# A change to a kernel

A Trainium2 kernel in raw Bass. Each change is traced through the code before it is run; then its result is given, and at the end why.

## The inputs

From the reference program:

~~~python
D_MODEL = 1024
BATCH = 1
SEQ = 1024
DEPTH = 1
DEC_BATCH = 8
DEC_SEQ = 8
PAST_LEN = 256
PAGE_SIZE = 128
MIX = D_MODEL
HEAD_DIM = 64
NSA_WIDTH = D_MODEL // 2
NSA_HEADS = NSA_WIDTH // HEAD_DIM
NSA_KV_HEADS = 2
NSA_GROUP = NSA_HEADS // NSA_KV_HEADS
NSA_BLOCK = 64
NSA_TOPK = 16
WINDOW = 512
N_NSA_KV = 6
DN_WIDTH = D_MODEL // 4
DN_HEADS = DN_WIDTH // HEAD_DIM
DN_DK = HEAD_DIM
DN_DV = HEAD_DIM
DN_CONV_W = 4
DN_CHUNK = 64
DN_CONV_DIM = 3 * DN_WIDTH
S5_WIDTH = D_MODEL - NSA_WIDTH - DN_WIDTH
S5_GROUP_CH = 16
S5_GROUPS = S5_WIDTH // S5_GROUP_CH
S5_STATE = 64
D_FF = 4 * D_MODEL
Q_BLOCK = 128
NORM_EPS = 1e-6
BIG = 1e9
NEG_INF = -1e30
SPLIT_WIDTHS = (NSA_WIDTH, N_NSA_KV * NSA_KV_HEADS * HEAD_DIM, NSA_HEADS * 3,
                3 * DN_WIDTH, DN_HEADS, DN_HEADS, DN_WIDTH, S5_WIDTH)
IN_WIDTH = sum(SPLIT_WIDTHS)
kernel_name = 'hymba_nsa_gdn_s5_decode_step'
~~~

The reference program's inputs, by name, type and shape:

~~~text
x_prompt: float32 [1, 1024, 1024]
x_sample: float32 [8, 8, 1024]
cache_nsa_kv: float32 [1, 20, 128, 4, 2, 64]
cache_win_kv: float32 [1, 8, 256, 2, 2, 64]
state_dn_conv: float32 [1, 8, 3, 768]
state_dn: float32 [1, 8, 4, 64, 64]
state_s5_re: float32 [1, 8, 16, 64]
state_s5_im: float32 [1, 8, 16, 64]
page_table: int32 [8, 2]
ln1: float32 [1, 1024]
ln2: float32 [1, 1024]
ln_f: float32 [1024]
w_in: float32 [1, 1024, 2592]
w_out: float32 [1, 1024, 1024]
nsa_wck: float32 [1, 2, 64]
nsa_wcv: float32 [1, 2, 64]
dn_conv_w: float32 [1, 768, 4]
dn_a_log: float32 [1, 4]
dn_dt_bias: float32 [1, 4]
dn_norm_w: float32 [1, 64]
s5_lambda_re: float32 [1, 16, 64]
s5_lambda_im: float32 [1, 16, 64]
s5_log_step: float32 [1, 16]
s5_b_re: float32 [1, 16, 64, 16]
s5_b_im: float32 [1, 16, 64, 16]
s5_c_re: float32 [1, 16, 16, 64]
s5_c_im: float32 [1, 16, 16, 64]
s5_d: float32 [1, 256]
s5_w_glu: float32 [1, 256, 256]
mlp_up: float32 [1, 1024, 4096]
mlp_down: float32 [1, 4096, 1024]
~~~

## The kernel

This version passes the check below. Parts that the changes do not touch are left out, as marked.

~~~python
from contextlib import ExitStack
import numpy as np
import concourse.bass as bass
from concourse import mybir
P = 128
F32 = mybir.dt.float32
F32R = mybir.dt.float32r
I32 = mybir.dt.int32
ALU = mybir.AluOpType
ACT = mybir.ActivationFunctionType
AX = mybir.AxisListType
D = 1024
KT = D // P
SEQ = 1024
NB, NQ = 8, 8
TOK = SEQ + NB * NQ
TILES = SEQ // P + 1
ROWS = [P] * (TILES - 1) + [NB * NQ]
TS = TILES - 1
PADT = TILES * P
GROUPS_N = [(0, 364), (364, 364), (728, 360)]
HD = 64
G, R = 2, 4
PAST = 256
PAGES = 2
# ... lines 26 to 32 left out
CONVN = PADC - 3
# ... lines 34 to 36 left out
EPS = 1e-6
# ... lines 38 to 67 left out
    sel = np.zeros((P, 2, 4, P), f)
# ... lines 69 to 88 left out
CONST_AT = {}
def constants_array():
    t = constant_tables()
    at, cols = 0, []
    for k, v in t.items():
        CONST_AT[k] = (at, v.shape[1])
# ... lines 95 to 106 left out
def norm_transpose(nc, m, name, gain, outT, source, load):
    with ExitStack() as ctx:
        sb = lambda n, s: ctx.enter_context(nc.sbuf_tensor(f"{name}_{n}", s, F32))
# ... lines 110 to 125 left out
        with nc.Block() as block:
            @block.sync
            def _(sp):
                sp.dma_start(gainT[:], gain).then_inc(gain_loaded, 16)
                if load:
                    for t in range(TILES):
                        if t >= 3:
                            sp.wait_ge(normed, t - 2)
                        src = m.x_prompt[t * P:(t + 1) * P, :] if t < TS else m.x_sample
                        sp.dma_start(x_at(t), src).then_inc(x_loaded[t % 3], 16)
# ... lines 136 to 165 left out
            def _(dve):
# ... lines 167 to 182 left out
                for t in range(TILES):
                    n = ROWS[t]
                    dve.wait_ge(squared, t + 1)
                    dve.tensor_scalar(stat[:n, 1, t:t + 1], stat[:n, 0, t:t + 1], 1.0 / D, EPS,
                                      ALU.mult, ALU.add).then_inc(var_ready, 1)
# ... lines 188 to 218 left out
def project(nc, m, name, chunks, widths, units, evacuation, feature, banks=range(8), side=None, evac=None,
            preload=None, out_by_dve=False):
# ... lines 221 to 305 left out
def token_projection(nc, m, tokens):
    stored, zeroed = m.sem("proj_stored"), m.sem("kv_zeroed")
    units = [(c, t) for c in range(TOKEN_CHUNKS) for t in range(TILES)]
    width = (KV + SMALL) // TOKEN_CHUNKS
    def evacuation(eng, scalar, u):
        c, t = units[u]
        rows = ROWS[t]
        src, dst = m.ps[:rows, u % 8, :width], tokens[:rows, t, width * c:width * (c + 1)]
        return eng.activation(dst, src, ACT.Copy) if scalar else eng.tensor_copy(dst, src)
    def stores(sp, evac):
# ... lines 316 to 325 left out
        sp.dma_start(m.win_sample[:, 0:PAST, :], m.cache_win).then_inc(stored, 16)
    def gpsimd(pool, _):
        pool.memset(m.small[64:128, TS, :], 0.0).then_inc(zeroed, 1)
    project(nc, m, "kvp", m.w_in[FEAT:], [width] * TOKEN_CHUNKS, units, evacuation, False, side={"stores": stores, "gpsimd": gpsimd},
            preload=m.token_raw)
def query_projection(nc, m):
    with ExitStack() as ctx:
        units = [(c, n) for c in range(4) for n in range(3)]
        convw = ctx.enter_context(nc.sbuf_tensor("convw", [P, 6, 4], F32))
        conv = m.mixT[:, 0:6, :]
        loaded, tap, conv_made, silu_made = (m.sem(f"conv_{n}") for n in ("loaded", "tap", "made", "silu"))
        def evacuation(eng, scalar, u):
            c, n = units[u]
            o, w = GROUPS_N[n]
            src, dst = m.ps[:, u % 8, :w], m.qT[:, c, o:o + w]
# ... lines 341 to 347 left out
        def vector(dve, u):
# ... lines 349 to 353 left out
            for j in range(4):
                src, w = m.dnx[:, f, j:j + CONVN], convw[:, f, j:j + 1]
                if j == 0:
                    dve.tensor_scalar(conv[:, f, :CONVN], src, w, None, ALU.mult).then_inc(tap, 1)
# ... lines 358 to 362 left out
        def silu(act, f):
            act.wait_ge(conv_made, f + 1)
            act.activation(conv[:, f, :SEQ], conv[:, f, :SEQ], ACT.Silu).then_inc(silu_made, 1)
            act.activation(m.convs[:, f].rearrange("p (b q) -> p b q", b=NB),
                           conv[:, f, 3 + SEQ:].rearrange("p (b s) -> p b s", b=NB)[:, :, :NQ],
                           ACT.Silu).then_inc(silu_made, 1)
# ... lines 369 to 375 left out
def feature_and_s5(nc, m):
    with ExitStack() as ctx:
        convbuf = ctx.enter_context(nc.sbuf_tensor("convbuf", [P, 6, NB, 3], F32))
        stored, conv_in, conv_put = m.sem("proj_stored"), m.sem("conv_in"), m.sem("conv_put")
        units = [(c, n) for c in range(8) for n in range(3)]
# ... lines 381 to 383 left out
        def evacuation(eng, scalar, u):
            c, n = units[u]
            o, w = GROUPS_N[n]
            src = m.ps[:, banks[u % 3], :w]
# ... lines 388 to 391 left out
            else:
                dst, part = m.dnx[:, c - 2, 3 + o:3 + SEQ], src[:, :SEQ - o]
# ... lines 394 to 398 left out
                src = src[:, SEQ - o:].rearrange("p (b s) -> p b s", b=NB)
            return eng.activation(dst, src, ACT.Copy) if scalar else eng.tensor_copy(dst, src)
        def stores(sp, evac):
# ... lines 402 to 404 left out
            sp.dma_start(m.conv_prompt, m.dnx[:, :, SEQ:SEQ + 3]).then_inc(stored, 16)
# ... lines 406 to 424 left out
class S5:
# ... lines 426 to 428 left out
    LR, LI, LS = range(3)
    (DT, MAG, TH, K, RS, RC, COS, SIN, AR, AI, DEN, FR, FI, T0, T1, T2) = range(16)
    def __init__(self, nc, m, stack, u_out):
        self.m, self.u_out = m, u_out
        M = self.M
        sb = lambda n, s: stack.enter_context(nc.sbuf_tensor(f"s5_{n}", s, F32))
        flat = m.mixT[:].rearrange("p k n -> p (k n)")
# ... lines 436 to 467 left out
    def load(self, pool):
        m = self.m
        at, w = CONST_AT["notfirst"]
        for dst, src in ((self.par[:], m.a["s5_par"]), (self.bpad, m.a["s5_b"]), (self.cpad[:], m.a["s5_c"]),
                         (self.dvec[:], m.a["s5_d"]), (self.h0[:], m.a["s5_h0"]), (self.wglu[:], m.a["w_glu"]),
                         (self.notfirst[:], m.const[:, at:at + w])):
            pool.dma_start(dst, src).then_inc(self.loaded, 16)
# ... lines 475 to 479 left out
    def pool(self, pool):
        bu, rot, rot_p, at = self.bu, self.rot, self.rot_p, self.shape
        pool.wait_ge(self.trig, 3)
        for c in range(self.CH):
# ... lines 484 to 486 left out
            for ri in range(2):
                pool.tensor_tensor(at(rot_p[:, ri], c), at(bu[:, ri], c), self.phase(1 - ri, c), ALU.mult).then_inc(self.pin, 1)
            pool.wait_ge(self.scanned, c + 1)
            for ri in range(2):
                pool.tensor_tensor(at(rot_p[:, ri], c), at(rot[:, ri], c), self.phase(1 - ri, c), ALU.mult).then_inc(self.pout, 1)
    def scalar(self, act, u):
# ... lines 493 to 497 left out
        if u == 1:
            act.wait_ge(self.e2, 1)
            act.activation(v[:, self.MAG], v[:, self.T0], ACT.Exp).then_inc(self.e1, 1)
# ... lines 501 to 556 left out
    def angles(self, dve):
        v, par, tt, link = self.v, self.par, dve.tensor_tensor, self.link
        DT, TH, K, RS, RC, T0, T1, T2 = (self.DT, self.TH, self.K, self.RS, self.RC, self.T0, self.T1, self.T2)
        dve.wait_ge(self.e1, 1)
        tt(v[:, T0], par[:, self.LR], v[:, DT], ALU.mult).then_inc(self.e2, 1)
# ... lines 562 to 575 left out
        dve.tensor_scalar(v[:, RC], v[:, T1], pi, -pi, ALU.min, ALU.max).then_inc(self.trig_in, 1)
    def over(self, c, n):
        return self.v[:, c].unsqueeze(2).to_broadcast([P, self.M, n])
    def input_matrix(self, dve):
        v, par, tt, link, h, rot = self.v, self.par, dve.tensor_tensor, self.link, self.h, self.rot
        LR, LI, AR, AI, DEN, FR, FI, T0, T1 = (self.LR, self.LI, self.AR, self.AI, self.DEN, self.FR, self.FI, self.T0, self.T1)
# ... lines 582 to 604 left out
        v, tt, link, h, cs, bu, magp = self.v, dve.tensor_tensor, self.link, self.h, self.cs, self.bu, self.magp
# ... lines 606 to 627 left out
    def y_out_of(self, dve, c):
        m, n = self.m, self.W[c]
        dve.wait_ge(self.yprod, c + 1)
        for ct in range(2):
            dve.scalar_tensor_tensor(m.mixT[:, 6 + ct, c * P:c * P + n], m.uT[:, ct, c * P:c * P + n], self.dvec[:, ct:ct + 1],
                                     m.ps[:, 4, ct * P:ct * P + n], ALU.mult, ALU.add).then_inc(self.y_out, 1)
    def chunk(self, dve, c):
        tt, link, n = dve.tensor_tensor, self.link, self.W[c]
        bu, rot, rot_p, h, at = self.bu, self.rot, self.rot_p, self.h, self.shape
# ... lines 637 to 664 left out
        tt(h[:, 1, :, :n], rot_p[:, 0, :, :n], rot_p[:, 1, :, :n], ALU.add).then_inc(self.h_ready, 1)
# ... lines 666 to 716 left out
def delta_net(nc, m):
    with ExitStack() as ctx:
        sb = lambda n, s: ctx.enter_context(nc.sbuf_tensor(f"dn_{n}", s, F32))
        sem = lambda n: m.sem(f"dn_{n}")
        H = 4
        NT = TILES
        flat_hT = m.mixT[:].rearrange("p k n -> p (k n)")
# ... lines 724 to 726 left out
        alog, dtb, normw = sb("alog", [P, H]), sb("dtb", [P, H]), sb("normw", [P, HD])
        minus_half = sb("minus_half", [P, NT * H])
        gate = sb("gate", [P, 12, NT, H])
        X, GG, BETA, GC, GL, NGC, EGC, EGL, EDEC, T0, T1, T2 = range(12)
        gm = sb("gm", [64, NB, H])
        egl_s = sb("egl_s", [P, NB, H])
        o_all = sb("o", [P, NT, 256])
# ... lines 734 to 745 left out
        S = sb("S", [P, 2, P])
# ... lines 747 to 749 left out
        vec, vec_pool, vec_act = sem("vec"), sem("vec_pool"), sem("vec_act")
# ... lines 751 to 759 left out
        vprod, v_ready, oprod, o_out, sprod, s_ready = (sem(n) for n in ("vprod", "v_ready", "oprod", "o_out", "sprod", "s_ready"))
        s_zero, stored, s_in = sem("s_zero"), sem("stored"), sem("s_in")
        osq, orn, fin, fturn, fout, zsilu = (sem(n) for n in ("osq", "orn", "fin", "fturn", "fout", "zsilu"))
        masked, ss_ready = sem("masked"), sem("ss_ready")
        Ss = flat_hT[:, :NB * 2 * P].rearrange("p (b c n) -> p b c n", b=NB, c=2)
        seq_col = flat_hT[:, NB * 2 * P:NB * 2 * P + CONST_AT["seq_col"][1]]
# ... lines 766 to 793 left out
        with nc.Block() as block:
            @block.sync
            def _(sp):
                sp.dma_start(alog[:], m.a_log).then_inc(params, 16)
                sp.dma_start(dtb[:], m.dt_bias).then_inc(params, 16)
                sp.dma_start(normw[:], m.norm_w).then_inc(params, 16)
                for n in names:
                    at, w = CONST_AT[n]
                    sp.dma_start(C[n][:], m.const[:, at:at + w]).then_inc(tables, 16)
# ... lines 803 to 809 left out
                sp.wait_ge(raw, NT)
                sp.dma_start(Ss, m.state_dn).then_inc(s_in, 16)
                at, w = CONST_AT["seq_col"]
                sp.dma_start(seq_col, m.const[:, at:at + w]).then_inc(s_in, 16)
# ... lines 814 to 817 left out
                sp.wait_ge(ss_ready, H)
# ... lines 819 to 825 left out
            def _(pool):
# ... lines 827 to 830 left out
                def scale(k):
# ... lines 832 to 834 left out
                    pool.tensor_tensor(rnorm[:n, x, :], ssq[:n, x, :], minus_half[:n, :8], ALU.pow).then_inc(rnorm_ready, 1)
# ... lines 836 to 850 left out
                for p, pair in enumerate(pairs()):
                    for s in range(levels(pair[0])):
                        for k in pair:
# ... lines 854 to 859 left out
                            if s == 1:
                                pool.wait_ge(t_ready, order(k, 0))
# ... lines 862 to 872 stand in the diff
                act.activation(alog[:], alog[:], ACT.Exp).then_inc(ex_ready, 1)
                act.wait_ge(lnin, 1)
                act.activation(gate[:, T1], gate[:, T1], ACT.Ln, bias=1.0).then_inc(ln_ready, 1)
                act.wait_ge(sums_out, 1)
                act.activation(gate[:, EGC], gate[:, GC], ACT.Exp).then_inc(gexp, 1)
                act.activation(gate[:, EGL], gate[:, GL], ACT.Exp).then_inc(gexp, 1)
                act.activation(gate[:, EDEC], gate[:, T0], ACT.Exp).then_inc(gexp, 1)
# ... lines 880 to 900 left out
                def decay_of(k):
# ... lines 902 to 905 left out
                    for h in range(H):
                        act.activation(decay[:n, h, :n], m.ps[:n, 6, h * P:h * P + n], ACT.Exp,
                                       bias=gate[:n, NGC, k, h:h + 1]).then_inc(decay_ready, 1)
# ... lines 909 to 912 left out
                for p, pair in enumerate(pairs()):
# ... lines 914 to 925 left out
                    for k in pair:
# ... lines 927 to 931 left out
                                           ACT.Copy, scale=-1.0).then_inc(w_ready, 1)
                        act.wait_ge(vprod, k + 1)
# ... lines 934 to 940 stand in the diff
                                   heads(m.ps[:, k % 2, :])[:, 0:2, :ROWS[k]], ACT.Copy).then_inc(fout, 1)
            @block.vector
            def _(dve):
                link = Link(dve, vec)
                dve.wait_ge(params, 48)
                bcH = lambda t: t[:].unsqueeze(1).to_broadcast([P, NT, H])
                link(dve.tensor_tensor(gate[:, X], m.small[:, :, 24:28], bcH(dtb), ALU.add))
                link(dve.tensor_scalar(gate[:, T1], gate[:, X], -1.0, None, ALU.mult))
                dve.tensor_tensor(gate[:, T0], gate[:, X], gate[:, T1], ALU.min).then_inc(x_ready, 1)
                dve.wait_ge(ex_ready, 3)
                link(dve.tensor_scalar(gate[:, T2], gate[:, T2], 1.0, None, ALU.add))
                dve.reciprocal(gate[:, BETA], gate[:, T2]).then_inc(lnin, 1)
# ... lines 953 to 958 left out
                dve.tensor_tensor(gm[:], gate[:64, GG, TS, :].unsqueeze(1).to_broadcast([64, NB, H]),
                                  C["seq_row"][:64, :].unsqueeze(2).to_broadcast([64, NB, H]), ALU.mult).then_inc(g_ready, 1)
# ... lines 961 to 964 left out
                dve.tensor_tensor(gate[:, T0], gate[:, GL], gate[:, GC], ALU.subtract).then_inc(sums_out, 1)
# ... lines 966 to 992 left out
                for p, pair in enumerate(pairs()):
# ... lines 994 to 1011 left out
                    for k in pair:
# ... lines 1013 to 1016 left out
                        for h in range(H):
                            half = slice(64 * (h % 2), 64 * (h % 2) + 64)
                            blk = S[half, h // 2, half]
                            last = dve.scalar_tensor_tensor(blk, blk, gate[half, EGL, k, h:h + 1],
                                                            m.ps[half, 3 * x, (h // 2) * P + 64 * (h % 2):(h // 2) * P + 64 * (h % 2) + 64],
                                                            ALU.mult, ALU.add)
                        last.then_inc(s_ready, 1)
                        dve.wait_ge(oprod, k + 1)
# ... lines 1025 to 1030 stand in the diff
                col = seq_col.rearrange("p (b n) -> p b n", b=NB)
                for c in range(2):
                    dve.tensor_tensor(wTm[:, c], wT[:, 0, c, :n].unsqueeze(1).to_broadcast([P, NB, n]), col, ALU.mult)
                    dve.tensor_tensor(qgm[:, c], qgT[:, TS % 4, c, :n].unsqueeze(1).to_broadcast([P, NB, n]), col, ALU.mult)
# ... lines 1035 to 1040 stand in the diff
                    blk = Ss[half, :, h // 2, half]
                    link(dve.tensor_tensor(blk, blk, egl_s[half, :, h:h + 1].to_broadcast([64, NB, 64]), ALU.mult))
                    upd = m.ps[half, 4:8, :].rearrange("p a n -> p (a n)").rearrange("p (b c n) -> p b c n", b=NB, c=2)
# ... lines 1044 to 1061 stand in the diff
                pe.wait_ge(g_ready, 1)
                g = gate[:, GG, 0:TS, :].rearrange("p t h -> p (t h)")
                bank = m.ps[:, 0, :]
                pe.matmul(bank[:, 0:32], C["upto"][:], g, start=True, stop=True)
                pe.matmul(bank[:, 32:36], C["upto_s"][:64, :], gate[:64, GG, TS, :], start=True, stop=True)
# ... lines 1067 to 1071 left out
                def rows_of(k):
# ... lines 1073 to 1075 left out
                    for f in range(6):
                        src = conv[:, f, k * P:(k + 1) * P] if k < TS else convs[:, f, :]
                        last = pe.transpose(m.ps[:n, 6 + f // 4, (f % 4) * P:(f % 4) * P + P], src, m.ident[:])
                    last.then_inc(raw, 1)
                def turn(k):
                    n, x = ROWS[k], k % 2
                    pe.wait_ge(normed, k + 1)
                    pe.wait_ge(scaled, 4 * k + 2)
                    pe.wait_ge(qk_out, 2 * k + 2)
                    pe.wait_ge(vb_out, k + 1)
                    for c, src in enumerate((qk[:n, x, 0:128], qk[:n, x, 128:256], qk[:n, x, 256:384], qk[:n, x, 384:512],
                                             kb[:n, 0:128], kb[:n, 128:256], qg[:n, 0:128], qg[:n, 128:256])):
                        last = pe.transpose(m.ps[:, 7 - c // 4, (c % 4) * P:(c % 4) * P + n], src, m.ident[:n, :n])
                    last.then_inc(turned, 1)
                def grams(k, heads_of, bank):
                    n = ROWS[k]
                    for i, h in enumerate(heads_of):
                        half = slice(64 * (h % 2), 64 * (h % 2) + 64)
                        kT = featT[half, 2 + h // 2, :n]
# ... lines 1095 to 1115 left out
                for p, pair in enumerate(pairs()):
                    for s in range(levels(pair[0])):
                        for k in pair:
# ... lines 1119 to 1122 left out
                            elif k >= 2:
                                pe.wait_ge(v_ready, k - 1)
                                pe.wait_ge(o_out, k - 1)
# ... lines 1126 to 1142 left out
                    for k in pair:
# ... lines 1144 to 1150 left out
                        if k == TS:
# ... lines 1152 to 1167 left out
                            pe.wait_ge(v_ready, NT)
                            pe.wait_ge(v_ready, TS)
                            pe.wait_ge(o_out, TS)
# ... lines 1171 to 1203 left out
                        for h in range(H):
                            last = pe.matmul(obank[:, h * HD:(h + 1) * HD], aqkT[:, k % 4, h, :], vnew[:, h * HD:(h + 1) * HD],
                                             start=False, stop=h == 3, skip_group_check=True)
# ... lines 1207 to 1214 stand in the diff
                        last = pe.transpose(m.ps[:, k % 2, c * P:c * P + ROWS[k]], o_all[:ROWS[k], k, c * P:(c + 1) * P],
                                            m.ident[:ROWS[k], :ROWS[k]])
                    last.then_inc(fturn, 1)
def key_prep(nc, m, held):
    hold = lambda n, s: held.enter_context(nc.sbuf_tensor(n, s, F32))
    m.kselT, m.kwinT = hold("kselT", [P, TOK]), hold("kwinT", [P, TOK])
    m.kcT, m.vc = hold("kcT", [P, 16]), hold("vc", [16, P])
    m.wck, m.wcv = hold("wck", [P, 4]), hold("wcv", [P, 2, 62])
    with ExitStack() as ctx:
        sb = lambda n, s: ctx.enter_context(nc.sbuf_tensor(f"prep_{n}", s, F32))
# ... lines 1225 to 1228 left out
        with nc.Block() as block:
# ... lines 1230 to 1253 left out
            def _(act):
                act.activation(m.small[:, :, 0:24], m.small[:, :, 0:24], ACT.Sigmoid).then_inc(gates, 1)
# ... lines 1256 to 1259 left out
            def _(dve):
                dve.wait_ge(turned, 5)
                for c, dst in enumerate((m.kselT, m.kwinT)):
                    dve.tensor_copy(dst[:, SEQ:TOK], m.ps[:, 4, c * P:c * P + 64]).then_inc(out, 1)
                dve.wait_ge(pooled, 1)
                for g in range(G):
                    half = slice(64 * g, 64 * g + 64)
                    src = m.ps[half, 5, 0:32].rearrange("p (t g b) -> p t g b", t=TS, g=G)[:, :, g, :]
                    dve.tensor_copy(m.kcT[half, :].rearrange("p (t b) -> p t b", t=TS), src).then_inc(out, 1)
                dve.tensor_copy(m.vc[:], m.ps[:16, 6, 0:P]).then_inc(out, 1)
def prompt_attention(nc, m):
    with ExitStack() as ctx:
        sb = lambda n, s: ctx.enter_context(nc.sbuf_tensor(f"pa_{n}", s, F32))
        sem = lambda n: m.sem(f"pa_{n}")
        SLOTS = 8
        WIN_AT, CMP_AT, WIDTH = SEQ, SEQ + 640, SEQ + 640 + 16
        probs = sb("probs", [P, SLOTS, WIDTH])
# ... lines 1277 to 1280 left out
        (loaded, score_ready, score_out, nm_ready, exp_done, turned, pt_ready, pv_step, o_out, vec) = (
            sem(n) for n in ("loaded", "score_ready", "score_out", "nm_ready", "exp_done", "turned",
                             "pt_ready", "pv_step", "o_out", "vec"))
        vec_pool, scaled_pool, scaled_dve = sem("vec_pool"), sem("scaled_pool"), sem("scaled_dve")
# ... lines 1285 to 1290 stand in the diff
        def pieces(i):
            out = [(o, min(512, (i + 1) * P - o), m.kselT, o, dsel[:, 1024 - (i + 1) * P + o:])
                   for o in range(0, (i + 1) * P, 512)]
            f, nw = window(i)
            out += [(WIN_AT + o, min(512, nw * P - o), m.kwinT, f * P + o, dwin[:, (f - i) * P + 512 + o:])
# ... lines 1296 to 1299 left out
        def steps(n):
            i, g = units[n]
            f, nw = window(i)
            v = slice(g * HD, (g + 1) * HD)
            out = [(P * t, P, m.kv[:, t, VSEL:VSEL + P][:, v]) for t in range(i + 1)]
            out += [(WIN_AT + P * t, P, m.kv[:, f + t, VWIN:VWIN + P][:, v]) for t in range(nw)]
            return out + [(CMP_AT, 16, m.vc[:, v])]
# ... lines 1307 to 1315 stand in the diff
                for name, dst in (("dist_sel", dsel), ("dist_win", dwin), ("dist_cmp", dcmp)):
                    at, w = CONST_AT[name]
                    sp.dma_start(dst[:], m.const[:, at:at + w]).then_inc(loaded, 16)
                sp.dma_start(m.out_raw[0][:], m.a["w_out"][0]).then_inc(m.out_raw[1], 16)
            @block.tensor
            def _(pe):
                count = [0]
                def scores(n, r):
                    i, g = units[n]
                    half = slice(64 * g, 64 * g + 64)
                    for _, w, keys, k0, _ in pieces(i):
                        c = count[0]
                        if c >= RING:
                            pe.wait_ge(score_out, c - RING + 1)
                        pe.matmul(m.ps[:, c % RING, :w], m.qT[half, r, i * P:(i + 1) * P], keys[half, k0:k0 + w],
                                  start=True, stop=True).then_inc(score_ready, 1)
                        count[0] += 1
                def multiply(n, s):
                    st = first_step[n] + s
                    _, k, values = steps(n)[s]
                    half = slice(64 * units[n][1], 64 * units[n][1] + 64)
                    if s == 0 and n >= 2:
                        pe.wait_ge(o_out, n - 1)
# ... lines 1339 to 1349 stand in the diff
                            pe.wait_ge(pt_ready, st - 1)
                        for h in range(R):
                            last = pe.transpose(m.ps[:k, 4 + st % 2, h * P:(h + 1) * P],
                                                probs[:, (R * n + h) % SLOTS, col:col + k], m.ident[:])
# ... lines 1354 to 1368 stand in the diff
                count = [0]
                dve.wait_ge(loaded, 48)
                def rows(e):
                    n, r = e // R, e % R
                    i, g = units[n]
                    x = e % SLOTS
                    if n >= 2 and r == 0:
                        dve.wait_ge(turned, first_step[n - 1])
                    for col, w, _, _, table in pieces(i):
                        dve.wait_ge(score_ready, count[0] + 1)
                        last = dve.scalar_tensor_tensor(probs[:, x, col:col + w], table[:, :w], 2.0 ** -(4 * g + r + 1),
                                                        m.ps[:, count[0] % RING, :w], ALU.mult, ALU.add)
                        last.then_inc(score_out, 1)
                        count[0] += 1
                    dve.wait_ge(score_out, count[0])
                    for b, (o, w) in enumerate(branches(i)):
                        last = dve.tensor_reduce(mx[:, x, b:b + 1], probs[:, x, o:o + w], AX.X, ALU.max)
                    link(last)
                    dve.tensor_scalar(nm[:, x, :], mx[:, x, :], MFLOOR, -1.0, ALU.max, ALU.mult).then_inc(nm_ready, 1)
# ... lines 1388 to 1422 left out
            def _(act):
                def exps(e):
                    i, _ = units[e // R]
                    x = e % SLOTS
                    act.wait_ge(nm_ready, e + 1)
                    for b, (o, w) in enumerate(branches(i)):
# ... lines 1429 to 1454 stand in the diff
        sem = lambda n: m.sem(f"sa_{n}")
        ck, cw = m.ck, m.cw
        kT = sb("kT", [P, 2, NB * PAGES * P])
        dist, dcmp, slope = sb("dist", [P, 2, 320]), sb("dcmp", [P, 2, 32]), sb("slope", [P, 2])
        gsel = sb("gsel", [P, 2, R, P])
        qS = sb("qS", [P, NB, R, NQ])
        kcT, vc = sb("kcT", [P, 32]), sb("vc", [32, P])
# ... lines 1462 to 1472 stand in the diff
             "nm_ready", "exp_done", "scaled", "p_turned", "p_out", "pv", "o_out", "vec", "q_out"))
        jobs = [(which, j) for which in range(2) for j in range(4)]
        with nc.Block() as block:
            @block.sync
            def _(sp):
                for name, dst in (("sdist", dist[:].rearrange("p h n -> p (h n)")), ("sdist_cmp", dcmp[:].rearrange("p h n -> p (h n)")),
                                  ("sslope", slope[:]), ("gate_sel", gsel[:].rearrange("p h r n -> p (h r n)"))):
                    at, w = CONST_AT[name]
                    sp.dma_start(dst, m.const[:, at:at + w]).then_inc(consts, 16)
            @block.tensor
            def _(pe):
                pe.wait_ge(m.sem("caches_loaded"), 16 * (NB * PAGES + 1))
                pe.wait_ge(consts, 64)
                for j, (which, a) in enumerate(jobs):
                    if j >= 4:
                        pe.wait_ge(t_out, j - 3)
                    for c in range(4):
                        src = ck[:, 4 * a + c, 256:384] if which == 0 else cw[:, 4 * a + c, 0:128]
# ... lines 1491 to 1500 left out
                for h in range(2):
                    for r in range(R):
                        last = pe.matmul(m.ps[:, 6 + h, 0:6], gsel[:64, h, r, :], gt[:, :, r, :], start=r == 0, stop=r == R - 1)
                last.then_inc(gate_prod, 1)
                pe.wait_ge(t_out, 8)
# ... lines 1506 to 1525 stand in the diff
                    for c, o in enumerate((0, P, 320, 320 + P)):
                        pe.transpose(m.ps[:, 6, c * P:(c + 1) * P], probs[:, o:o + P], m.ident[:])
                    for c, o in enumerate((PAST, 320 + PAST)):
                        pe.transpose(m.ps[:64, 7, c * P:(c + 1) * P], probs[:, o:o + NEW], m.ident[:])
                    pe.transpose(m.ps[:32, 7, 2 * P:3 * P], probs[:, 640:672], m.ident[:]).then_inc(p_turned, 1)
                    pe.wait_ge(p_out, 3 * (it + 1))
                    if it >= 2:
                        pe.wait_ge(o_out, it - 1)
# ... lines 1534 to 1539 left out
                    for b in range(4):
                        rows = slice(32 * b, 32 * b + 32)
# ... lines 1542 to 1548 left out
            def _(act):
                for r in range(R):
                    act.activation(qS[:, :, r, :], m.qT[:, r, SEQ:TOK].rearrange("p (b q) -> p b q", b=NB),
                                   ACT.Copy).then_inc(q_out, 1)
# ... lines 1553 to 1564 stand in the diff
                    act.activation(PT[:, 0:4, :], m.ps[:, 6, :].rearrange("p (c n) -> p c n", c=4), ACT.Copy).then_inc(p_out, 1)
                    act.activation(PT[:64, 4:6, :], m.ps[:64, 7, 0:256].rearrange("p (c n) -> p c n", c=2), ACT.Copy).then_inc(p_out, 1)
                    act.activation(PT[:32, 6, :], m.ps[:32, 7, 256:384], ACT.Copy).then_inc(p_out, 1)
                    act.wait_ge(pv, it + 1)
                    half = slice(64 * g, 64 * g + 64)
                    dst = m.mixT[half, 0:4, SEQ + 32 * h:SEQ + 32 * h + 32].rearrange("p r (b q) -> p r b q", b=4)
                    src = m.ps[half, 3 + it % 2, 0:P].rearrange("p (b r q) -> p r b q", b=4, r=R)
                    for r in range(R):
                        last = act.activation(dst[:, r], src[:, r], ACT.Copy)
                    last.then_inc(o_out, 1)
            @block.vector
            def _(dve):
                link = Link(dve, vec)
                dve.wait_ge(pooled, 1)
                for g in range(G):
                    half = slice(64 * g, 64 * g + 64)
                    src = m.ps[half, 4, 0:64].rearrange("p (j g b) -> p j g b", j=16, g=G)[:, :, g, :]
                    dve.tensor_copy(kcT[half, :].rearrange("p (j b) -> p j b", j=16), src).then_inc(pool_out, 1)
                dve.tensor_copy(vc[:], m.ps[:32, 5, 0:P]).then_inc(pool_out, 1)
                dve.wait_ge(gate_prod, 1)
# ... lines 1585 to 1604 stand in the diff
                    for b, c in enumerate((1, 2, 0)):
                        last = dve.tensor_tensor(fac[:, it, b:b + 1], fac[:, it, b:b + 1], gates[:, h, 3 * g + c:3 * g + c + 1], ALU.mult)
                    link(last)
                    for b, (o, w) in enumerate(BR):
                        last = dve.tensor_scalar(probs[:, o:o + w], probs[:, o:o + w], fac[:, it, b:b + 1], None, ALU.mult)
                    last.then_inc(scaled, 1)
def output_projection(nc, m):
    with ExitStack() as ctx:
        sb = lambda n, s, dt=F32: ctx.enter_context(nc.sbuf_tensor(f"out_{n}_sb", s, dt))
        sem = lambda n: m.sem(f"out_{n}")
        mix2 = [sb(n, [P, KT, PADT], F32R) for n in ("mix_hi", "mix_lo")]
        units = [(c, t) for c in range(OUT_CHUNKS) for t in range(TILES)]
# ... lines 1617 to 1619 left out
        def load_x(sp, _):
            for t in range(TILES):
                src = m.x_prompt[t * P:(t + 1) * P, :] if t < TS else m.x_sample
                sp.dma_start(m.x2[:ROWS[t], t, :], src).then_inc(x_loaded[t], 16)
# ... lines 1624 to 1626 left out
        def pad(pool, _):
            for part in mix2:
                pool.memset(part[:, :, TOK:].bitcast(F32), 0.0).then_inc(padded, 1)
# ... lines 1630 to 1651 left out
        def evacuation(dve, _, u):
# ... lines 1653 to 1656 left out
            part = m.x2[:n, t, width * c:width * (c + 1)]
# ... lines 1658 to 1663 left out
def mlp_products(nc, m):
    with ExitStack() as ctx:
        sb = lambda n, s, dt=F32R: ctx.enter_context(nc.sbuf_tensor(f"mlp_{n}", s, dt))
# ... lines 1667 to 1675 left out
        RT = 2
# ... lines 1677 to 1693 left out
        units = []
# ... lines 1695 to 1705 left out
        with nc.Block() as block:
            @block.sync
            def _(sp):
                for kind, g in phases[1:]:
                    if g:
                        sp.wait_ge(lo_made[kind], g)
                    src = m.a["w_" + kind][g].rearrange("p a n -> p (a n)")
                    sp.dma_start(raw[kind][:], src).then_inc(loaded[kind], 16)
# ... lines 1714 to 1772 left out
            def _(pool):
                for part in hid:
                    pool.memset(part[:, :, :, TOK:].bitcast(F32), 0.0).then_inc(padded, 1)
                for u, (kind, g, a, b) in enumerate(units):
                    if kind == "up":
                        w = GROUPS_N[b][1]
                        pool.wait_ge(rectified, rank[u])
                        part = rect[:, (rank[u] - 1) % RT, :w]
                        pool.tensor_tensor(part, part, part, ALU.mult).then_inc(squared, 1)
            @block.vector
            def _(dve):
# ... lines 1784 to 1787 left out
                def variance(t):
                    n = ROWS[t]
                    dve.wait_ge(rowsq, t + 1)
                    dve.tensor_scalar(stat[:n, 1, t:t + 1], stat[:n, 0, t:t + 1], 1.0 / D, EPS, ALU.mult, ALU.add).then_inc(var_ready, 1)
# ... lines 1792 to 1798 left out
                for u, (kind, g, a, b) in enumerate(units):
# ... lines 1800 to 1817 left out
                    part = m.x2[:n, a, 512 * b:512 * b + 512]
                    dve.tensor_tensor(part, part, m.ps[:n, u % 8, :], ALU.add).then_inc(added, 1)
# ... lines 1820 to 1855 left out
def hymba_layer(nc, a, o, stages):
    m = Memory()
    with ExitStack() as ctx:
# ... lines 1859 to 1871 left out
        m.ps = ctx.enter_context(nc.psum_tensor("ps", [P, 8, 512], F32))
# ... lines 1873 to 1883 left out
        with nc.Block() as block:
            @block.sync
            def _(sp):
                at, w = CONST_AT["ident"]
                sp.dma_start(m.ident[:], m.const[:, at:at + w]).then_inc(ident_loaded, 16)
                sp.wait_ge(ident_loaded, 16)
        right = lambda stack, n, s, dt=F32: stack.enter_context(nc.sbuf_tensor(n, s, dt, side="right"))
        with ExitStack() as mixed:
            m.mixT = mixed.enter_context(nc.sbuf_tensor("mixT", [P, KT, PADC], F32))
# ... lines 1893 to 1927 left out
def host_inputs(i):
# ... lines 1929 to 1956 left out
    for g in range(16):
        rows, ch = slice((g % 2) * 64, (g % 2) * 64 + 64), slice((g % 8) * 16, (g % 8) * 16 + 16)
        for ri, part in enumerate(("re", "im")):
# ... lines 1960 to 2006 left out
~~~

## The check

Each version is built for the chip and then run in the instruction-level simulator with its race detector on. The run must end, and the outputs must be finite and agree with the reference within bounds. A version can fail by a data race, a semaphore race, a deadlock, NaN or inf, wrong values, a read of memory that it has not written, or a refusal by the build. The simulator fills memory that was never written with NaN and refuses most reads of bytes that still belong to an earlier tile. The race detector takes semaphore waits and drains, with what follows from them, as order. Queue order serves between TensorE's matmuls and transposes, except in the row-tile case below; on another engine it does not order a compute instruction's write after an earlier compute instruction's read, whatever the distance. It also counts as data races, when nothing orders them, two engines on one PSUM bank and 32-partition quadrant, reads included; two matmuls from different row tiles of one tiling mode into one bank and quadrant; and two Pool instructions in which different Q7 cores both read or both write the same 16 partitions, the cores being counted from each operand's start partition. A wait on an engine's compute instruction covers its earlier compute instructions. Most reads of SBUF or PSUM bytes last written under another tensor's name are refused, padding included.

## Change 1, to the kernel above

~~~diff
--- before.py
+++ after.py
@@ -862,11 +862,13 @@
                             mask = C["level"][:n, s * P:s * P + n].unsqueeze(1).to_broadcast([n, H, n])
                             pool.tensor_tensor(B[:n, x, :, :n], AT[:n, k % 4, :, :n], mask, ALU.mult).then_inc(b_ready, 1)
                         after_level(p, s, {1: scale})
-                pool.wait_ge(osq, 1)
-                pool.tensor_tensor(gate[:, T1].rearrange("p t h -> p (t h)"), gate[:, T0].rearrange("p t h -> p (t h)"),
-                                   minus_half[:], ALU.pow).then_inc(orn, 1)
+                for i, (t0, t1) in enumerate(((0, TS), (TS, NT))):
+                    part = lambda c: gate[:, c, t0:t1].rearrange("p t h -> p (t h)")
+                    pool.wait_ge(osq, i + 1)
+                    pool.tensor_tensor(part(T1), part(T0), minus_half[:, :H * (t1 - t0)], ALU.pow).then_inc(orn, 1)
             @block.scalar
             def _(act):
+                act.activation(m.small[:, :, 32:], m.small[:, :, 32:], ACT.Silu).then_inc(zsilu, 1)
                 act.wait_ge(x_ready, 1)
                 act.activation(gate[:, T1], gate[:, T0], ACT.Exp).then_inc(ex_ready, 1)
                 act.activation(gate[:, T2], m.small[:, :, 28:32], ACT.Exp, scale=-1.0).then_inc(ex_ready, 1)
@@ -934,7 +936,6 @@
                         if k:
                             act.wait_ge(oprod, k)
                         act.activation(vnew[:n, :], m.ps[:n, 3 * x + 1, :256], ACT.Copy).then_inc(v_ready, 1)
-                act.activation(m.small[:, :, 32:], m.small[:, :, 32:], ACT.Silu).then_inc(zsilu, 1)
                 for k in range(NT):
                     act.wait_ge(fturn, k + 1)
                     act.activation(m.mixT[:, 4:6, k * P:k * P + ROWS[k]],
@@ -1025,6 +1026,23 @@
                         dve.tensor_copy(o_all[:, k, :], m.ps[:, 3 * x + 2, :256]).then_inc(o_out, 1)
                         if k % 2 == 0 and second_of(p) is not None:
                             decayed(second_of(p), 1)
+                def finish(i, t0, t1):
+                    dve.wait_ge(o_out, t1)
+                    dve.wait_ge(vec_pool, 2)
+                    part = o_all[:, t0:t1, :].rearrange("p t n -> p (t n)")
+                    by_head = part.rearrange("p (a d) -> p a d", d=HD)
+                    at = NB * 2 * P + CONST_AT["seq_col"][1]
+                    squares = flat_hT[:, at + t0 * 256:at + t1 * 256]
+                    a = H * (t1 - t0)
+                    ms, rn = (gate[:, c, t0:t1].rearrange("p t h -> p (t h)") for c in (T0, T1))
+                    link(dve.tensor_tensor(squares, part, part, ALU.mult))
+                    link(dve.tensor_reduce(ms, squares.rearrange("p (a d) -> p a d", d=HD), AX.X, ALU.add))
+                    dve.tensor_scalar(ms, ms, 1.0 / HD, EPS, ALU.mult, ALU.add).then_inc(osq, 1)
+                    link(dve.tensor_tensor(by_head, by_head, normw[:].unsqueeze(1).to_broadcast([P, a, HD]), ALU.mult))
+                    dve.wait_ge(orn, i + 1)
+                    link(dve.tensor_tensor(by_head, by_head, rn.unsqueeze(2).to_broadcast([P, a, HD]), ALU.mult))
+                    dve.wait_ge(zsilu, 1)
+                    dve.tensor_tensor(o_all[:, t0:t1, :], o_all[:, t0:t1, :], m.small[:, t0:t1, 32:], ALU.mult).then_inc(fin, 1)
                 n = NB * NQ
                 dve.wait_ge(w_ready, 2 * NT)
                 dve.wait_ge(s_in, 32)
@@ -1035,6 +1053,7 @@
                 for b in range(NB):
                     last = dve.tensor_scalar(kdecm(b), kdec[:n, TS % 4, :], C["seq_row"][:n, b:b + 1], None, ALU.mult)
                 last.then_inc(masked, 1)
+                finish(0, 0, TS)
                 dve.wait_ge(sprod, NT)
                 for h in range(H):
                     half = slice(64 * (h % 2), 64 * (h % 2) + 64)
@@ -1044,18 +1063,7 @@
                     dve.tensor_tensor(blk, blk, upd[:, :, h // 2, half], ALU.add).then_inc(ss_ready, 1)
                 dve.wait_ge(oprod, NT)
                 dve.tensor_copy(o_all[:n, TS, :], m.ps[:n, 2, :256]).then_inc(o_out, 1)
-                dve.wait_ge(o_out, NT)
-                dve.wait_ge(vec_pool, 2)
-                flat = o_all[:].rearrange("p t (h d) -> p (t h) d", h=H)
-                squares = flat_hT[:, NB * 2 * P:NB * 2 * P + NT * 256]
-                link(dve.tensor_tensor(squares, o_all[:].rearrange("p t n -> p (t n)"), o_all[:].rearrange("p t n -> p (t n)"), ALU.mult))
-                link(dve.tensor_reduce(gate[:, T0].rearrange("p t h -> p (t h)"), squares.rearrange("p (a d) -> p a d", d=HD), AX.X, ALU.add))
-                dve.tensor_scalar(gate[:, T0], gate[:, T0], 1.0 / HD, EPS, ALU.mult, ALU.add).then_inc(osq, 1)
-                link(dve.tensor_tensor(flat, flat, normw[:].unsqueeze(1).to_broadcast([P, NT * H, HD]), ALU.mult))
-                dve.wait_ge(orn, 1)
-                link(dve.tensor_tensor(flat, flat, gate[:, T1].rearrange("p t h -> p (t h)").unsqueeze(2).to_broadcast([P, NT * H, HD]), ALU.mult))
-                dve.wait_ge(zsilu, 1)
-                dve.tensor_tensor(o_all[:], o_all[:], m.small[:, :, 32:], ALU.mult).then_inc(fin, 1)
+                finish(1, TS, NT)
             @block.tensor
             def _(pe):
                 pe.wait_ge(tables, 16 * len(names))
@@ -1207,8 +1215,8 @@
                         last.then_inc(oprod, 1)
                         if k % 2 == 0 and second_of(p) is not None:
                             odd_grams(second_of(p))
-                pe.wait_ge(fin, 1)
                 for k in range(NT):
+                    pe.wait_ge(fin, 1 if k < TS else 2)
                     if k >= 2:
                         pe.wait_ge(fout, k - 1)
                     for c in range(2):
@@ -1285,6 +1293,7 @@
         minus_one = sb("minus_one", [P, 3])
         units = [(i, g) for i in range(TS) for g in range(G)]
         RING = 4
+        PARTS = 5
         def window(i):
             f = max(0, i - WINDOW // P)
             return f, i - f + 1
@@ -1307,9 +1316,9 @@
         first_step = [0]
         for n in range(len(units)):
             first_step.append(first_step[-1] + len(steps(n)))
-        def part(n, r):
+        def part(n, q):
             k = len(steps(n))
-            return range(k * r // R, k * (r + 1) // R)
+            return range(k * q // PARTS, k * (q + 1) // PARTS)
         with nc.Block() as block:
             @block.sync
             def _(sp):
@@ -1339,11 +1348,11 @@
                     pe.wait_ge(pt_ready, st + 1)
                     pe.matmul(m.ps[half, 6 + n % 2, :], values, PT[:k, st % PTN, :], start=s == 0,
                               stop=s == len(steps(n)) - 1).then_inc(pv_step, 1)
-                def turn(n, r):
-                    if r == 0:
+                def turn(n, q):
+                    if q == 0:
                         pe.wait_ge(scaled_pool, (R - 1) * (n + 1))
                         pe.wait_ge(scaled_dve, n + 1)
-                    for s in part(n, r):
+                    for s in part(n, q):
                         col, k, _ = steps(n)[s]
                         st = first_step[n] + s
                         if st >= 2:
@@ -1354,15 +1363,15 @@
                         last.then_inc(turned, 1)
                         if s:
                             multiply(n, s - 1)
-                    if r == R - 1:
+                    if q == PARTS - 1:
                         multiply(n, len(steps(n)) - 1)
                 pe.wait_ge(loaded, 48)
                 for n in range(len(units) + 1):
-                    for r in range(R):
-                        if n < len(units):
-                            scores(n, r)
+                    for q in range(PARTS):
+                        if q < R and n < len(units):
+                            scores(n, q)
                         if n:
-                            turn(n - 1, r)
+                            turn(n - 1, q)
             @block.vector
             def _(dve):
                 link = Link(dve, vec)
@@ -1429,26 +1438,26 @@
                         last = act.activation(probs[:, x, o:o + w], probs[:, x, o:o + w], ACT.Exp, bias=nm[:, x, b:b + 1],
                                               accum_out=rs[:, x, b:b + 1])
                     last.then_inc(exp_done, 1)
-                def copies(n, r):
-                    for s in part(n, r):
+                def copies(n, q):
+                    for s in part(n, q):
                         st = first_step[n] + s
                         k = steps(n)[s][1]
                         act.wait_ge(turned, st + 1)
                         if st >= PTN:
                             act.wait_ge(pv_step, st - PTN + 1)
                         act.activation(PT[:k, st % PTN, :], m.ps[:k, 4 + st % 2, :], ACT.Copy).then_inc(pt_ready, 1)
-                    if r == R - 1:
+                    if q == PARTS - 1:
                         i, g = units[n]
                         half = slice(64 * g, 64 * g + 64)
                         act.wait_ge(pv_step, first_step[n + 1])
                         act.activation(m.mixT[half, 0:4, i * P:(i + 1) * P],
                                        m.ps[half, 6 + n % 2, :].rearrange("p (h n) -> p h n", h=R), ACT.Copy).then_inc(o_out, 1)
                 for n in range(len(units) + 1):
-                    for r in range(R):
+                    for q in range(PARTS):
                         if n:
-                            copies(n - 1, r)
-                        if n < len(units):
-                            exps(R * n + r)
+                            copies(n - 1, q)
+                        if q < R and n < len(units):
+                            exps(R * n + q)
 def sample_attention(nc, m):
     with ExitStack() as ctx:
         sb = lambda n, s: ctx.enter_context(nc.sbuf_tensor(f"sa_{n}", s, F32))
@@ -1462,11 +1471,14 @@
         gates = sb("gates", [P, 2, 6])
         NEW = 64
         WIDTH = 2 * (PAST + NEW) + 32
-        probs = sb("probs", [P, WIDTH])
+        probs_of = sb("probs", [P, 2, WIDTH])
         mx, nm, rs, fac = (sb(n, [P, 4, 3]) for n in ("mx", "nm", "rs", "fac"))
         PT = sb("PT", [P, 7, P])
         BR = [(0, PAST + NEW), (PAST + NEW, PAST + NEW), (2 * (PAST + NEW), 32)]
         items = [(g, h) for h in range(2) for g in range(G)]
+        def score_banks(it):
+            sel, win = ((0, 1), (2, 5))[it % 2]
+            return m.ps[:, sel, 0:PAST + NEW], m.ps[:, win, 0:PAST + NEW], m.ps[:, sel, PAST + NEW:PAST + NEW + 32]
         (consts, turned, t_out, pooled, pool_out, gate_prod, gate_out, sc, sc_out, nm_ready, exp_done,
          scaled, p_turned, p_out, pv, o_out, vec, q_out) = (sem(n) for n in (
              "consts", "turned", "t_out", "pooled", "pool_out", "gate_prod", "gate_out", "sc", "sc_out",
@@ -1506,20 +1518,28 @@
                 pe.wait_ge(q_out, R)
                 pe.wait_ge(pool_out, 3)
                 pe.wait_ge(gate_out, 1)
-                for it, (g, h) in enumerate(items):
+                def scores(it):
+                    g, h = items[it]
                     half = slice(64 * g, 64 * g + 64)
-                    if it:
-                        pe.wait_ge(sc_out, it)
+                    if it >= 2:
+                        pe.wait_ge(sc_out, it - 1)
+                    sel, win, cmp = score_banks(it)
                     for b in range(4):
                         rows = slice(32 * b, 32 * b + 32)
                         seq = 4 * h + b
                         q = qS[half, seq].rearrange("p r q -> p (r q)")
-                        pe.matmul(m.ps[rows, 0, 0:PAST], q, kT[half, 0, seq * PAST:(seq + 1) * PAST], start=True, stop=True)
-                        pe.matmul(m.ps[rows, 0, PAST:PAST + NEW], q, m.kselT[half, SEQ:TOK], start=True, stop=True)
-                        pe.matmul(m.ps[rows, 1, 0:PAST], q, kT[half, 1, seq * PAST:(seq + 1) * PAST], start=True, stop=True)
-                        pe.matmul(m.ps[rows, 1, PAST:PAST + NEW], q, m.kwinT[half, SEQ:TOK], start=True, stop=True)
-                        last = pe.matmul(m.ps[rows, 2, 0:32], q, kcT[half, :], start=True, stop=True)
+                        pe.matmul(sel[rows, 0:PAST], q, kT[half, 0, seq * PAST:(seq + 1) * PAST], start=True, stop=True)
+                        pe.matmul(sel[rows, PAST:], q, m.kselT[half, SEQ:TOK], start=True, stop=True)
+                        pe.matmul(win[rows, 0:PAST], q, kT[half, 1, seq * PAST:(seq + 1) * PAST], start=True, stop=True)
+                        pe.matmul(win[rows, PAST:], q, m.kwinT[half, SEQ:TOK], start=True, stop=True)
+                        last = pe.matmul(cmp[rows, :], q, kcT[half, :], start=True, stop=True)
                     last.then_inc(sc, 1)
+                scores(0)
+                for it, (g, h) in enumerate(items):
+                    half = slice(64 * g, 64 * g + 64)
+                    probs = probs_of[:, it % 2]
+                    if it + 1 < len(items):
+                        scores(it + 1)
                     pe.wait_ge(scaled, it + 1)
                     if it:
                         pe.wait_ge(p_out, 3 * it)
@@ -1553,12 +1573,17 @@
                 for j, (which, a) in enumerate(jobs):
                     act.wait_ge(turned, j + 1)
                     act.activation(kT[:, which, 512 * a:512 * a + 512], m.ps[:, j % 4, :], ACT.Copy).then_inc(t_out, 1)
-                for it, (g, h) in enumerate(items):
+                def exps(it):
+                    probs = probs_of[:, it % 2]
                     act.wait_ge(nm_ready, it + 1)
                     for b, (o, w) in enumerate(BR):
                         last = act.activation(probs[:, o:o + w], probs[:, o:o + w], ACT.Exp, bias=nm[:, it, b:b + 1],
                                               accum_out=rs[:, it, b:b + 1])
                     last.then_inc(exp_done, 1)
+                exps(0)
+                for it, (g, h) in enumerate(items):
+                    if it + 1 < len(items):
+                        exps(it + 1)
                     act.wait_ge(p_turned, it + 1)
                     if it:
                         act.wait_ge(pv, it)
@@ -1585,20 +1610,26 @@
                 dve.tensor_copy(gates[:], m.ps[:, 6:8, 0:6]).then_inc(gate_out, 1)
                 dve.wait_ge(gate_out, 1)
                 dve.wait_ge(consts, 64)
-                for it, (g, h) in enumerate(items):
+                def rows(it):
+                    g, h = items[it]
+                    probs = probs_of[:, it % 2]
                     dve.wait_ge(sc, it + 1)
-                    if it:
-                        dve.wait_ge(p_turned, it)
-                    for b, (o, w) in enumerate(BR):
+                    if it >= 2:
+                        dve.wait_ge(p_turned, it - 1)
+                    for b, ((o, w), src) in enumerate(zip(BR, score_banks(it))):
                         table = dist[:, h, :] if b < 2 else dcmp[:, h, :]
-                        last = dve.scalar_tensor_tensor(probs[:, o:o + w], table, slope[:, g:g + 1], m.ps[:, b, 0:w],
-                                                        ALU.mult, ALU.add)
+                        last = dve.scalar_tensor_tensor(probs[:, o:o + w], table, slope[:, g:g + 1], src, ALU.mult, ALU.add)
                     last.then_inc(sc_out, 1)
                     dve.wait_ge(sc_out, it + 1)
                     for b, (o, w) in enumerate(BR):
                         last = dve.tensor_reduce(mx[:, it, b:b + 1], probs[:, o:o + w], AX.X, ALU.max)
                     link(last)
                     dve.tensor_scalar(nm[:, it, :], mx[:, it, :], MFLOOR, -1.0, ALU.max, ALU.mult).then_inc(nm_ready, 1)
+                rows(0)
+                for it, (g, h) in enumerate(items):
+                    probs = probs_of[:, it % 2]
+                    if it + 1 < len(items):
+                        rows(it + 1)
                     dve.wait_ge(exp_done, it + 1)
                     link(dve.tensor_scalar(rs[:, it, :], rs[:, it, :], 1e-30, None, ALU.max))
                     link(dve.reciprocal(fac[:, it, :], rs[:, it, :]))
~~~

### Trace

1. The hunks, in order.
- dn Pool: the `pow` is split into tiles 0..7 and tile 8; `osq` and `orn` now count to 2; `gate[:, T0/T1]`, `minus_half`.
- dn ScalarE: the Silu on `m.small[:, :, 32:]` (`zsilu`) moves from the end of the stream to its start.
- dn VectorE: `finish(0, 0, 8)` after `masked`, `finish(1, 8, 9)` at the end; `squares` moves past `seq_col` in `flat_hT` (`m.mixT`); `fin` counts to 2.
- dn TensorE: `fin` is waited per tile, 1 for k<8 and 2 for k=8; banks 0 and 1.
- Prompt attention: the steps are cut into 5 parts instead of 4 on TensorE and ScalarE.
- Sample attention: `probs` has two slots; score banks (0,1) and (2,5), with `cmp` in columns 320:352 of the `sel` bank; `scores`, `exps` and `rows` run one item ahead.

2. Moved Silu. It works in place on columns 32 and up. The other readers of `m.small` in the printed lines take 24:28 and 28:32, which are disjoint. An earlier stage writes `m.small`, and `dve` already reads it here after only `params`. Silu followed by Exp costs a table load, which the compiler places. `dve.wait_ge(zsilu, 1)` orders the gating multiply after it.

3. Does `finish(0)` deadlock? It waits on `o_out` 8 (VectorE's own copies, k=0..7), `vec_pool` 2, `orn` 1 and `zsilu` 1. Pool reaches `osq` 1 after its level loop. VectorE has already passed `w_ready` 18, so every tile's levels are done and Pool needs nothing later from VectorE. `masked` is raised before `finish(0)`, so TensorE's sample tile proceeds. TensorE's final loop comes after tile 8 and waits on `fin`; `sprod` 9 and `oprod` 9 precede it. The waits form no cycle.

4. `squares` placement. `Ss` takes columns 0:2048 and `seq_col` takes 2048:2560 (8×64, from `col`). `finish(0)` writes 2560:4608 and `finish(1)` writes 4608:4864. `CONVN = PADC - 3`, and `conv[:, f, 3 + SEQ:]` splits into 8 sequences of 3+8 columns, which gives PADC = 3+1024+88 = 1115. Row 4 of `mixT` then starts at 4460. ScalarE's final copy for tile k writes 4460+128k onward in row 4.
- k=0 writes 4460:4588, inside `finish(0)`'s squares. The chain is the reduce, `link`, `fin` 1, `fturn` 1, the copy, so it is ordered after the read.
- k=1 writes 4588:4716, k=2 writes 4716:4844 and k=3 writes 4844:4972. All three overlap 4608:4864.

5. Are those copies ordered with `finish(1)`? The copy for k=1 needs `fturn` 2. TensorE gives that after `pe.wait_ge(fin, 1 if k < TS else 2)`, which is 1 for k=1. `finish(1)` writes `squares` after `o_out` 9, `oprod` 9 and `vec_pool`, with no wait on `fout` or `fturn`. The copy waits on nothing of VectorE later than `fin` 1. These would be two unordered writes plus the reduce's read. PADC itself stands in left-out lines; the 1115 is inferred from the split. The printed bound is PADC ≥ 3+SEQ+64 = 1091, giving row 4 a start of at least 4364. For any PADC from 1091 to 1215, row 4 begins below 4864 and its first 1024 columns cover part of 4608:4864. The overlap holds over that whole range.

6. PSUM in the same tail. The transposes for k=0 and k=1 write `m.ps[:, k % 2, ...]`, banks 0 and 1, after `fin` 1 only. VectorE's tail reads `m.ps[half, 4:8, :]` and `m.ps[:n, 2, :256]`, which are other banks. ScalarE's `vnew` copy for tile 8 reads bank `3 * x + 1` = 1 with x=0, and tile 8's `aqkT` product uses `vnew`, behind `pe.wait_ge(v_ready, NT)`. Banks 0 and 1 are therefore free. TensorE reads `o_all` tile 8 only under `fin` 2.

7. `gate` slices. `gate[:, c, 0:8]` is 32 contiguous columns and `gate[:, c, 8:9]` is 4; `minus_half` has 36. Pool's second `pow` writes T1 tile 8, disjoint from the first, behind `osq` 2. T0 was last read by the EDEC Exp (`gexp`); the wait on it is in left-out lines.

8. Prompt attention, PARTS=5. Unit 0 has 3 steps: the parts are [], [0], [], [1], [2]. Unit 15 has 8+5+1 = 14 steps, cut at 0, 2, 5, 8, 11, 14. Every step is covered once, and the closing `multiply` and output copy move to q=4. TensorE runs scores(n,q) then turn(n-1,q); ScalarE runs copies(n-1,q) then exps(4n+q). `turn(n-1,0)` needs the scaling of unit n-1, which needs exps(4n-1), issued at q=3 of the previous round. `scores(n,q)` needs ring slots freed by `rows`, whose r=0 wait `turned ≥ first_step[n-1]` was met a round earlier. Each wait points backward.

9. Sample attention banks. `scores(1)` writes banks 2 and 5. Bank 5 was read by the `vc` copy, covered by `pe.wait_ge(pool_out, 3)`. Bank 2 was read by the `kT` copies, covered by `t_out` 8. `scores(2)` reuses 0 and 1 after `sc_out` 1, and `scores(3)` reuses 2 and 5 after `sc_out` 2. `sel` ends at column 352 of 512. Each matmul has `start=True, stop=True`; the Trainium skill's page "PSUM — Partial Sum Buffer" states that such a start clears written-bits and not data, so the neighbouring columns survive. Items alternate g=0,1,0,1, so each bank set keeps one row tile. The PV product uses banks 3 and 4 by the printed read; its matmuls are left out.

10. Sample attention order. `rows(2)` overwrites slot 0 after `p_turned` 1, which follows `scaled` 1 and `exp_done` 1. VectorE runs rows(1), scale(0), rows(2); TensorE runs scores(1), turn(0), then `p_out` 3. ScalarE runs exps(1), needing rows(1), before the copies of item 0. In round 1, exps(2) needs rows(2), which needs `sc` 3 and `p_turned` 1. TensorE issues scores(2) after PV(0), which needs the copies of item 0, already issued. This closes without a cycle. The growth is 672×4 = 2688 bytes per partition.

11. Weighing. The one fault found is in steps 4 and 5: the lowered `fin` wait lets ScalarE write row 4 of `mixT` for tiles 1 to 3 while `finish(1)` writes and reads `squares` at 4608:4864. No semaphore orders them on any schedule, so the race detector should report it in `delta_net`, ahead of any wrong value. The doubt is the inferred PADC. The forecast is a data race.

Verdict before the run: it fails with a data race (chance of passing: 10 in 100).

### Result

The version failed with a data race.

~~~text
RaceCondition: Single-core race (core 0)
WRITE(mixT) without proper synchronization with prior op WRITE(mixT) which is Activation instruction #319, but this WRITE is only synchronized with Activation instructions through #317.
Prior Instruction I-4511 : ACT Activation wait:S[dn_fturn]>=2 out=[dt.float32@mixT_set+4588:[[8920, 128], [1115, 2], [1, 128]]] in=[dt.float32@ps_set+512:[[4096, 128], [1, 256]], 0, 1, 0] func=ActivationFunctionType.Copy  update:S[dn_fout]++1
Current Instruction I-5052 : DVE TensorTensor wait:S[dn_vec_pool]>=2 out=[dt.float32@mixT_set+4608:[[8920, 128], [1, 256]]] in=[dt.float32@dn_o_set+2048:[[2304, 128], [1, 256]], dt.float32@dn_o_set+2048:[[2304, 128], [1, 256]]] op=AluOpType.mult  update:S[dn_vec]++1
~~~

## Trying a fix

Steps 4 and 5 found this: I-4511 is tile 1's copy at 4588 in row 4, whose pitch 1115 confirms PADC; I-5052 is `finish(1)`'s `squares` at 4608. The scratch must leave row 4; reusing columns from 2560 keeps the early `fin`, unlike waiting on `fout`.

~~~diff
--- before.py
+++ after.py
@@ -1033,5 +1033,5 @@
                     by_head = part.rearrange("p (a d) -> p a d", d=HD)
                     at = NB * 2 * P + CONST_AT["seq_col"][1]
-                    squares = flat_hT[:, at + t0 * 256:at + t1 * 256]
+                    squares = flat_hT[:, at:at + (t1 - t0) * 256]
                     a = H * (t1 - t0)
                     ms, rn = (gate[:, c, t0:t1].rearrange("p t h -> p (t h)") for c in (T0, T1))
~~~

`finish(1)` now writes and reads 2560:2816, below row 4's start at 4460, so no tail copy touches it. `finish(0)` keeps 2560:4608, and its reduce is linked before `osq` 1, so reusing the columns is ordered on VectorE. No space or count changes. What remains is a later fault that this race hid, chiefly in the sample-attention pipeline, whose left-out lines cannot be checked; a pass is more likely. Chance of passing: 85 in 100.

The patched version passed the check.

The pass confirms that moving the second `squares` to 2560:2816 removes the conflict, though the patched version was not run on a chip. It cures the fault, adds no wait and gives up no part of the change. Two phrases go too far. "The scratch must leave row 4": having TensorE wait for `fin` 2 from k=1 on could also order the writes, the copies then coming after `finish(1, TS, NT)` has read `squares`. "keeps the early `fin`, unlike waiting on `fout`": such a wait would keep it too, but `squares` would then overwrite the finished output columns of tiles 1 to 3.

## Why change 1 failed

The check's rule decides the case: two engines that write the same bytes need an order that semaphore waits or drains establish. In the passing kernel every final copy sat behind a single `pe.wait_ge(fin, 1)`, which VectorE raised after its only reduce over `squares`.

A chip would be exposed too (not run): the Trainium skill's page "Trainium Architecture — The Big Picture" says engines are ordered only by semaphores, so `squares` could overwrite finished output columns.

The trace in hindsight. Step 5 decided it, on step 4's columns. Steps 4 and 5 inferred PADC and the 512 columns of `seq_col` from printed splits, and the message settles both. Step 6 took x=0 for tile 8 and relied on matmuls in left-out lines; step 7 left the T0 wait unseen; step 9 took the PV banks from the printed read. Step 2 listed the other readers of `m.small` in the printed lines as 24:28 and 28:32 only; `key_prep` also reads and writes 0:24, which is disjoint from 32: as well, so its conclusion stands. The repair touches none of these, and the patched version passes with them as they are, though no run tested them alone. The trace named no second fault, and the run showed none.

To carry over. When a final stage is split so that a consumer's wait is lowered for early tiles, compute in columns which scratch regions alias the buffer that the early consumers write. Then check that the later part's scratch is either disjoint from those writes or written and last read before them, ordered by a semaphore wait or a drain.
